# A change to a kernel

A Trainium2 kernel in Tile. Each change is traced through the code before it is run; then its result is given, and at the end why.

## The inputs

From the reference program:

~~~python
D_MODEL = 1024
BATCH = 1
SEQ = 256
DEPTH = 2
CHUNK = 64
HEAD_DIM = 64
N_HEADS = D_MODEL // HEAD_DIM
DECAY_LORA = 64
AAA_LORA = 64
GATE_LORA = 128
GN_EPS = 64e-5
RMS_EPS = 1e-6
Q_BLOCK = 128
D_FF = 3584
N_EXPERTS = 8
TOP_K = 2
MOE_ROW_BLOCK = 256
N_A = (DEPTH + 1) // 2
N_B = DEPTH // 2
kernel_name = 'hybrid_rwkv7_fox_moe_trunk'
_drawn_inputs = setup_inputs
def setup_inputs(seed: int = 0) -> dict:
    key = jax.random.key(seed)
    ks = iter(jax.random.split(key, 40))
    f32 = jnp.float32
    D, H, N, F, E = D_MODEL, N_HEADS, HEAD_DIM, D_FF, N_EXPERTS
    nrm = lambda shape, s: jax.random.normal(next(ks), shape, f32) * s
    uni = lambda shape, lo, hi: jax.random.uniform(next(ks), shape, f32, lo, hi)
    return {
        'x': nrm((BATCH, SEQ, D), 1.0),
        'norm_g': 1.0 + nrm((DEPTH, 2, D), 0.02),
        'final_g': 1.0 + nrm((D,), 0.02),
        'rwkv_mu': uni((N_A, 6, D), 0.0, 1.0),
        'rwkv_w_rkv': nrm((N_A, 3, D, D), D ** -0.5),
        'rwkv_w0': uni((N_A, D), -5.0, 1.0),
        'rwkv_w1': nrm((N_A, D, DECAY_LORA), D ** -0.5),
        'rwkv_w2': nrm((N_A, DECAY_LORA, D), 0.5 * DECAY_LORA ** -0.5),
        'rwkv_a0': nrm((N_A, D), 0.1),
        'rwkv_a1': nrm((N_A, D, AAA_LORA), D ** -0.5),
        'rwkv_a2': nrm((N_A, AAA_LORA, D), 0.5 * AAA_LORA ** -0.5),
        'rwkv_g1': nrm((N_A, D, GATE_LORA), D ** -0.5),
        'rwkv_g2': nrm((N_A, GATE_LORA, D), GATE_LORA ** -0.5),
        'rwkv_k_k': 0.85 + nrm((N_A, D), 0.02),
        'rwkv_k_a': 1.0 + nrm((N_A, D), 0.02),
        'rwkv_r_k': nrm((N_A, H, N), 0.1),
        'rwkv_gn_g': 1.0 + nrm((N_A, D), 0.02),
        'rwkv_gn_b': nrm((N_A, D), 0.02),
        'rwkv_w_o': nrm((N_A, D, D), D ** -0.5),
        'fox_w_in': nrm((N_B, D, 4 * D + H), D ** -0.5),
        'fox_b_f': uni((N_B, H), 1.0, 4.0),
        'fox_q_gain': 1.0 + nrm((N_B, N), 0.02),
        'fox_k_gain': 1.0 + nrm((N_B, N), 0.02),
        'fox_w_o': nrm((N_B, D, D), D ** -0.5),
        'ffn_w_gu': nrm((N_A, D, 2 * F), D ** -0.5),
        'ffn_w_down': nrm((N_A, F, D), F ** -0.5),
        'moe_w_router': nrm((N_B, D, E), D ** -0.5),
        'moe_w_gu': nrm((N_B, E, D, 2 * F), D ** -0.5),
        'moe_w_down': nrm((N_B, E, F, D), F ** -0.5),
    }
def setup_inputs(seed=0):
    import zlib
    import numpy as np
    out = dict(_drawn_inputs(seed))
    spreads = {}
    factors = {'final_g': 2.779,
     'rwkv_k_k': 3.128,
     'rwkv_gn_b': 3.929,
     'fox_q_gain': 8.0,
     'fox_k_gain': 4.17}
    for name, (base, spread) in spreads.items():
        noise = np.random.default_rng([zlib.crc32(name.encode()), seed]).standard_normal(out[name].shape)
        drawn = base * np.exp(spread * noise) if base else spread * noise
        out[name] = __import__('jax').numpy.asarray(drawn.astype(out[name].dtype))
    for name, factor in factors.items():
        out[name] = (out[name] * factor).astype(out[name].dtype)
    return out
~~~

## The kernel

This version passes the check below. Parts that the changes do not touch are left out, as marked.

~~~python
import math
from contextlib import ExitStack
import numpy as np
import concourse.bass as bass
import concourse.tile as tile
from concourse import mybir
from concourse._compat import with_exitstack
F32 = mybir.dt.float32
F32R = mybir.dt.float32r
I32 = mybir.dt.int32
AF = mybir.ActivationFunctionType
ALU = mybir.AluOpType
# ... lines 13 to 15 left out
D = 1024
# ... lines 17 to 20 left out
E = 8
KB = D // 128
# ... lines 23 to 38 left out
    after={'v': 'r'},
# ... lines 40 to 56 left out
for _n, _w in (("ident", 128), ("tri_in", 128), ("tri_ex", 128), ("gmask", 128), ("cind", 2), ("odd16", 1),
# ... lines 58 to 64 left out
def make_consts():
# ... lines 66 to 71 left out
    same = (p // 64) == (j // 64)
    put("ident", p == j)
# ... lines 74 to 91 left out
def tile_trunk(ctx: ExitStack, tc: tile.TileContext, x, norm_g, final_g, mu, w_rkv, w0, w1, w2, a0, a1, a2,
               g1, g2, k_k, k_a, r_k, gn_g, gn_b, w_o, f_w_in, f_bf, f_qg, f_kg, f_wo, ff_gu, ff_dn,
               m_wr, m_gu, m_dn, cst, out, stages=("rwkv", "ffn", "fox", "moe", "fin")):
    nc = tc.nc
    cpool = ctx.enter_context(tc.tile_pool(name="cpool", bufs=1))
    spool = ctx.enter_context(tc.tile_pool(name="spool", bufs=2))
    psum = ctx.enter_context(tc.tile_pool(name="psum", bufs=8, space=PSUM))
    dpool = ctx.enter_context(tc.tile_pool(name="dpool", bufs=1, space=DRAM))
    def ps(name="ps"):
        return psum.tile([128, 512], F32, name=name, tag="ps")
    res = [cpool.tile([128, D], F32, name=f"res{t}") for t in range(2)]
    nc.sync.dma_start(res[0], x[0, 0:128, :])
# ... lines 104 to 108 left out
    def cc(n, lo=0, hi=None, parts=slice(0, 128)):
        a, b = _C[n]
        for rng, t in ctile.items():
            if rng[0] <= a and b <= rng[1]:
                return t[parts, a - rng[0] + lo:(b if hi is None else a + hi) - rng[0]]
        raise KeyError(n)
    nc.sync.dma_start(res[1], x[0, 128:256, :])
    load_consts(cpool, C_RWKV)
    ident = cc("ident")
# ... lines 118 to 121 left out
    NV = 12
    vstack = ExitStack()
    vstack.enter_context(tc.using_default_side("right"))
    vrow = vstack.enter_context(tc.tile_pool(name="vrowp", bufs=1)).tile([NV, D], F32, name="vrow")
# ... lines 126 to 129 left out
    vt = cpool.tile([128, KB, NV], F32, name="vt")
    pv = ps("pv")
    for k in range(KB):
        nc.tensor.transpose(pv[:, k * NV:(k + 1) * NV], vrow[:, k * 128:(k + 1) * 128], ident[:NV, :NV])
    nc.vector.tensor_copy(vt, pv[:, :KB * NV].rearrange("p (k v) -> p k v", v=NV))
    vstack.close()
    def vcol(row, k):
        return vt[:, k, row:row + 1]
    kpn = lambda w: w.rearrange("(k p) n -> p k n", p=128)
    class Weights:
# ... lines 140 to 144 left out
        def load(self):
            while self.free and self.nd < len(self.specs):
# ... lines 147 to 150 left out
                self.raw.append((t, pool))
# ... lines 152 to 161 left out
        def split_next(self):
# ... lines 163 to 165 left out
            self.out.append(hl)
            self.nsp += 1
            if pool is not self.once:
                self.free.append(pool)
# ... lines 170 to 176 left out
    def split(src, hi, lo):
        nc.scalar.copy(hi, src)
        nc.vector.tensor_tensor(lo, src, hi.bitcast(F32), ALU.subtract)
    def mm3(o, lh, ll, rh, rl, first, last):
        nc.tensor.matmul(o, lh, rh, start=first, stop=False)
        nc.tensor.matmul(o, lh, rl, start=False, stop=False)
        nc.tensor.matmul(o, ll, rh, start=False, stop=last)
    def mm3s(o, wh, wl, xh, xl, first, last):
        nc.tensor.matmul(o, wh, xh, start=first, stop=False)
        nc.tensor.matmul(o, wh, xl, start=False, stop=False)
        nc.tensor.matmul(o, wl, xh, start=False, stop=last)
    def rms_stats(t):
        ss = spool.tile([128, 2], F32, name="ss", tag="ss", bufs=4)
        for i in range(2):
            nc.scalar.activation(ps("junk"), res[t][:, i * 512:(i + 1) * 512], AF.Square, accum_out=ss[:, i:i + 1])
        rs = spool.tile([128, 1], F32, name="rs", tag="rs", bufs=4)
        nc.vector.tensor_scalar(rs, ss[:, 1:2], 1.0 / D, RMS_EPS, ALU.mult, ALU.add)
        nc.scalar.activation(rs, ss[:, 0:1], AF.Sqrt, bias=rs, scale=1.0 / D)
        nc.vector.reciprocal(rs, rs)
        return rs
    def rms_T(uT, grow, t):
        n = KB // len(uT)
        rs = rms_stats(t)
        for hf in range(2):
            xn = spool.tile([128, 512], F32, name="xn", tag="xn")
            nc.scalar.activation(xn, res[t][:, hf * 512:(hf + 1) * 512], AF.Copy, scale=rs)
            p = ps("ptr")
            for j in range(4):
                nc.tensor.transpose(p[:, j * 128:(j + 1) * 128], xn[:, j * 128:(j + 1) * 128], ident)
            for i in range(4 // n):
                k = hf * 4 + i * n
                nc.vector.tensor_tensor(
                    uT[k // n][:, :, t * 128:(t + 1) * 128],
                    p[:, i * n * 128:(i + 1) * n * 128].rearrange("p (j t) -> p j t", t=128),
                    vt[:, k:k + n, grow:grow + 1].to_broadcast([128, n, 128]), ALU.mult)
    class Norm:
        def __init__(self, grow, u32, uh=None, ul=None):
            self.grow, self.u32, self.uh, self.ul = grow, u32, uh, ul
            self.rs, self.ss, self.late = [None] * 2, {}, []
        def stat(self, t, hf):
            if hf == 0 and t not in self.ss:
                self.ss[t] = spool.tile([128, 2], F32, name="ss", tag="ss", bufs=4)
            nc.scalar.activation(ps("junk"), res[t][:, hf * 512:(hf + 1) * 512], AF.Square,
                                 accum_out=self.ss[t][:, hf:hf + 1])
        def scale(self, t):
            if self.rs[t] is None:
                self.rs[t] = spool.tile([128, 1], F32, name="rs", tag="rs", bufs=4)
            rs, ss = self.rs[t], self.ss[t]
            nc.vector.tensor_scalar(rs, ss[:, 1:2], 1.0 / D, RMS_EPS, ALU.mult, ALU.add)
            nc.scalar.activation(rs, ss[:, 0:1], AF.Sqrt, bias=rs, scale=1.0 / D)
            nc.vector.reciprocal(rs, rs)
        def rows(self, t, hf):
            ts = slice(t * 128, (t + 1) * 128)
            p = ps("ptr")
            for j in range(4):
                k = hf * 4 + j
                nc.tensor.transpose(p[:, j * 128:(j + 1) * 128], res[t][:, k * 128:(k + 1) * 128], ident)
            u = self.u32[hf][:, :, ts]
            nc.vector.tensor_tensor(u, p.rearrange("p (j t) -> p j t", t=128),
                                    vt[:, hf * 4:hf * 4 + 4, self.grow:self.grow + 1].to_broadcast([128, 4, 128]),
                                    ALU.mult)
            if self.uh is not None:
                split(u, self.uh[hf][:, :, ts], self.ul[hf][:, :, ts])
        def added(self, t, hf):
            self.flush()
            self.late.append((t, hf))
        def flush(self):
            for t, hf in self.late:
                with tc.high_priority(offset=AHEAD):
                    self.rows(t, hf)
                    self.stat(t, hf)
                    if hf == 1:
                        self.scale(t)
            self.late = []
        def all(self):
            for t in range(2):
                for hf in range(2):
                    self.added(t, hf)
            self.flush()
        def across(self, pool):
            p = ps("prs")
            for t in range(2):
                nc.tensor.matmul(p[:, t * 128:(t + 1) * 128], self.rs[t].to_broadcast([128, 128]), ident,
                                 start=True, stop=True)
            rsb = pool.tile([128, T], F32, name="rsb")
            nc.vector.tensor_copy(rsb, p[:, 0:T])
# ... lines 263 to 266 left out
    def add_res(t, nh, p):
        cs = slice(nh * 512, (nh + 1) * 512)
        with tc.high_priority(offset=AHEAD):
            nc.vector.tensor_tensor(res[t][:, cs], res[t][:, cs], p, ALU.add)
    def out_proj_part(pw, W, k0, a, lhs, norm=None):
        ws = [W.get() for _ in range(2)]
        for t in range(2):
            for nh in range(2):
# ... lines 275 to 277 left out
                if k0 + a == KB:
                    add_res(t, nh, pw[t][nh])
                    norm.added(t, nh)
# ... lines 281 to 287 left out
    def ffn_specs():
        sp = []
        for c in range(7):
            for gu in range(2):
                for kh in range(2):
                    n0 = gu * F + c * 512
                    sp.append((kpn(ff_gu[0])[:, kh * 4:kh * 4 + 4, n0:n0 + 512], (4, 512)))
        return sp + [(dn_view(ff_dn[0])[c], (2, D)) for c in range(14)]
    def fox_specs():
# ... lines 297 to 299 left out
        for c in range(4):
            n0 = 3 * D + c * 256
            sp.append((kpn(f_w_in[0])[:, :, n0:n0 + 256], (8, 256)))
        return sp + op_specs(f_wo[0], 4)
    CH = [(0, 1024), (1024, 1024), (2048, 1024), (3072, 512)]
    def expert_specs(wg, wd):
        sp = []
        for n0, w in CH:
            a = 2048 // w
            for gu in range(2):
                for i in range(KB // a):
                    sp.append((kpn(wg)[:, i * a:(i + 1) * a, gu * F + n0:gu * F + n0 + w], (a, w)))
        dn = dn_view(wd)
        return sp + [(dn[c], (2, D)) for c in range(14)]
    def rwkv():
        es = ExitStack()
        qpool = es.enter_context(tc.tile_pool(name="rq", bufs=8))
        xpool = es.enter_context(tc.tile_pool(name="rx", bufs=2))
        mpool = es.enter_context(tc.tile_pool(name="rm", bufs=2))
        wsp = es.enter_context(tc.tile_pool(name="rws", bufs=OPT["sb"]))
        upool = es.enter_context(tc.tile_pool(name="ru", bufs=OPT["nu"]))
        lpool = es.enter_context(tc.tile_pool(name="rl", bufs=2))
        wraw = es.enter_context(tc.tile_pool(name="rwr", bufs=4))
        U2 = lambda shape, name, dt=F32: upool.tile(shape, dt, name=name, tag="u")
        h3 = lambda a: a.rearrange("p (h d) -> p h d", d=HD)
        half = lambda c: slice(64 * (c % 2), 64 * (c % 2) + 64)
# ... lines 326 to 332 left out
        def free(n, kind):
            stock[kind].extend([now[0]] * n)
# ... lines 335 to 338 left out
        def weave(parts):
# ... lines 340 to 353 left out
            while live:
                best = None
                for it in list(live):
                    while it[3] is not None and it[3][0] in "WBUQ":
# ... lines 358 to 370 left out
                    if it[3] is None:
# ... lines 372 to 381 left out
                    if best is None or t < best[0] - OPT["slack"]:
                        best = t, it
                if best is None:
                    assert it[3] is None, ["no part can go on", {k: len(v) for k, v in stock.items()},
# ... lines 386 to 395 left out
                else:
                    end = t + (pe_cost(t, cost, 1.0 if weight is None else weight) if eng == "P" else cost)
# ... lines 398 to 408 left out
        hw = lpool.tile([65, T], F32, name="hw", bufs=1)
        ha = lpool.tile([65, T], F32, name="ha", bufs=1)
        hg = lpool.tile([128, T], F32, name="hg", bufs=1)
        nc.gpsimd.memset(hw[64:65, :], 1.0)
        nc.gpsimd.memset(ha[64:65, :], 1.0)
        def lora_w(parts, name):
            w = qpool.tile([128, KB, 128], F32, name=name, tag="Q")
            wm = qpool.tile([128, KB, 128], F32, name=name + "m", tag="Q")
            for src, n, c0, m in parts:
                nc.scalar.dma_start(w[:, :, c0:c0 + m], kpn(src))
                nc.vector.tensor_tensor(wm[:, :, c0:c0 + m], w[:, :, c0:c0 + m],
                                        vt[:, :, 4 + n:5 + n].to_broadcast([128, KB, m]), ALU.mult)
# ... lines 421 to 432 left out
        def lora_wa():
            yield "B", 1
            p = []
            yield from lora1(lwa, p.append)
# ... lines 437 to 443 left out
        def lora_g():
# ... lines 445 to 447 left out
            yield from lora1(lg, p.append)
# ... lines 449 to 512 left out
        def weights():
            ns = []
            for i, key in enumerate(wkey):
# ... lines 516 to 522 left out
                ns.append(i)
# ... lines 524 to 532 left out
        def mm(o, x, w, first, last):
            if w[1] is None:
# ... lines 535 to 539 left out
        def project():
            for n, (key, nh) in enumerate(OPT["proj"]):
                yield "B", 2
                pp = [ps("pp") for _ in range(2)]
                for i in range(4):
                    yield "W", ("w", n * 4 + i), ("x", key, i)
                    x = xs[key, i]
                    for t in range(2):
                        yield "P", 1.72 if x[1] is None else 1.3
                        for j in range(2):
                            sl = (slice(None), j, slice(t * 128, t * 128 + 128))
                            mm(pp[t], [None if a is None else a[sl] for a in x],
                               [None if a is None else a[:, j, :] for a in wts[n * 4 + i]],
# ... lines 553 to 556 left out
                    if last(2, "x", key, i) and (key != "k" or i % 2 == 1):
                        free(1 if x[1] is None else 2, "Q" if key == "k" else "U")
# ... lines 559 to 580 left out
        def bonus(nh, t):
# ... lines 582 to 584 left out
            nc.gpsimd.tensor_tensor(h3(v), h3(v), bsum[nh, t][:, :, None].to_broadcast([128, 8, HD]), ALU.mult)
# ... lines 586 to 591 left out
        def decay_w(nh):
# ... lines 593 to 595 left out
            cs = slice(nh * 512, (nh + 1) * 512)
            w2s, a2s = U2([65, 512], "w2s"), U2([65, 512], "a2s")
            yield "D", (0.4, 0.05, 0.4, 0.05, 0.73, 0.73, 0.73)
            nc.scalar.dma_start(w2s[0:64, :], w2[0][:, cs])
            nc.scalar.dma_start(w2s[64:65, :], w0[:, cs])
            nc.scalar.dma_start(a2s[0:64, :], a2[0][:, cs])
            nc.scalar.dma_start(a2s[64:65, :], a0[:, cs])
# ... lines 603 to 606 left out
            Mab[nh] = mpool.tile([64, 4, 8, 64], F32, name="Mab")
            nhc[nh] = w2s, a2s, kkb, kab, rkb
            mark("dw", nh)
        def operands(nh, t):
# ... lines 611 to 613 left out
            ts = slice(t * 128, (t + 1) * 128)
# ... lines 615 to 649 left out
            nc.scalar.activation(sq, kk, AF.Square)
# ... lines 651 to 664 left out
            nc.vector.tensor_tensor(h3(kk), h3(kk), rn[:, :, None].to_broadcast([128, 8, HD]), ALU.mult)
# ... lines 666 to 696 left out
            bsum[nh, t] = lpool.tile([128, 8], F32, name="bs", tag=f"bs{nh}{t}", bufs=1)
# ... lines 698 to 700 left out
        def transposed(nh, t, src, o):
# ... lines 702 to 704 left out
            for j in range(4):
                js = slice(j * 128, (j + 1) * 128)
                nc.tensor.transpose(pa[:, js], src[:, js], ident)
# ... lines 708 to 713 left out
        def bkt(nh, t):
            yield "W", ("BK", nh, t)
            for c in (2 * t, 2 * t + 1):
# ... lines 717 to 719 left out
                for j in range(4):
                    js = slice(j * 128, (j + 1) * 128)
                    nc.tensor.transpose(pb[:, js], BK[nh, c][:, js], ident)
# ... lines 723 to 729 left out
        def grams(nh, t):
            for c in (2 * t, 2 * t + 1):
# ... lines 732 to 734 left out
                for par in range(2):
# ... lines 736 to 743 left out
                    h4 = slice(par * 4, par * 4 + 4)
                    for r0, t0, t1, dst in ((0, 0, 64, Mab[nh][:, c, h4, :]), (0, 64, 128, Mrb[nh, c][:, h4, :]),
                                            (64, 0, 128, q[64:128, :, c % 2, :])):
                        yield "V", cost_v(4 * (t1 - t0))
                        mk = cc("gmask", t0, t1, parts=slice(r0, r0 + 64))
                        nc.vector.tensor_tensor(dst, pg3[r0:r0 + 64, :, t0:t1],
                                                mk[:, None, :].to_broadcast([64, 4, t1 - t0]), ALU.mult)
# ... lines 751 to 753 left out
        def solve(nh):
# ... lines 755 to 757 left out
            rows = lambda b: slice(32 * b, 32 * b + 32)
# ... lines 759 to 767 left out
            pr = [slice(0, 64), slice(64, 128)]
# ... lines 769 to 774 left out
            for s in range(1, 31):
                n, w = (s + 1) // 2, 31 - s
                yield "V", 0.25 + 2 * n * w / 960
                tm = lpool.tile([128, 128], F32, name="tm", tag="tm", bufs=2)
                tm = tm[:, 0:n * w].rearrange("p (a b) -> p a b", b=w)
                nc.vector.tensor_tensor(tm, W[:, 0:n, s:s + 1].to_broadcast([128, n, w]),
                                        U[:, s:s + 1, s + 1:32].to_broadcast([128, n, w]), ALU.mult)
# ... lines 782 to 797 left out
            for hf in range(2):
                hq = slice(16 * hf, 16 * hf + 16)
# ... lines 800 to 808 left out
                for j in range(16):
                    nc.tensor.matmul(pB[0:32, j * 32:(j + 1) * 32], m2[rows(0), 16 * hf + j, rows(1)], x11[:, j, :],
# ... lines 811 to 814 left out
                for j in range(16):
                    nc.tensor.matmul(pW[0:32, j * 32:(j + 1) * 32], bsb[:, j, :], w22[:, 16 * hf + j, :],
# ... lines 817 to 821 left out
                for c in (2 * hf, 2 * hf + 1):
                    mark("solve", nh, c)
        def chain(nh, par):
            g3 = lambda a: h3(a)[:, par:8:2, :]
            yield "W", ("v", nh)
            for c in range(4):
# ... lines 828 to 837 left out
                PCb = PC[nh][:, par:8:2, c:c + 1].to_broadcast([64, 4, 64])
# ... lines 839 to 844 left out
                if c < 3:
                    yield "G", cost_g(256), "i"
                    sp = lpool.tile([64, 4, 64], F32, name="sp", tag="sp", bufs=3)
                    nc.gpsimd.tensor_tensor(sp, g3(v)[0:64], PCb, ALU.mult)
                yield "A", cost_a(256)
                rh = lpool.tile([64, 256], F32, name="rh", tag="rh", bufs=3)
# ... lines 851 to 858 left out
                if c < 3:
# ... lines 860 to 866 left out
                    tmp = lpool.tile([64, 4, 64], F32, name="st", tag="st", bufs=2)
# ... lines 868 to 880 left out
        def gates(nh):
# ... lines 882 to 902 left out
        def finish(nh, t):
            yield "W", ("chain", nh, 0, 2 * t + 1), ("chain", nh, 1, 2 * t + 1), ("gate", nh), ("bonus", nh, t)
            y = yt[nh, t]
            yield "U", 4
            st = lpool.tile([128, 16], F32, name="gst", tag="gst", bufs=3)
            mean, rstd = st[:, 0:8], st[:, 8:16]
            yield "V", 2 * cost_v(512) + 0.07
            nc.vector.tensor_reduce(mean, h3(y), AX.X, ALU.add)
            nc.vector.tensor_scalar(mean, mean, 1.0 / HD, None, ALU.mult)
            nc.vector.tensor_tensor(h3(y), h3(y), mean[:, :, None].to_broadcast([128, 8, HD]), ALU.subtract)
            yield "A", cost_a(512)
            sq = U2([128, 512], "ysq")
            nc.scalar.activation(sq, y, AF.Square)
            yield "V", cost_v(512), "i"
            nc.vector.tensor_tensor(y, y, gnb[nh], ALU.mult)
            yield "V", cost_v(512)
            nc.vector.tensor_reduce(rstd, h3(sq), AX.X, ALU.add)
            yield "A", 0.2, "q"
            nc.scalar.activation(rstd, rstd, AF.Sqrt, bias=epsr[:, 0:1], scale=1.0 / HD)
            yield "V", 0.07 + 2 * cost_v(512)
            nc.vector.reciprocal(rstd, rstd)
            nc.vector.tensor_tensor(h3(y), h3(y), rstd[:, :, None].to_broadcast([128, 8, HD]), ALU.mult)
            nc.vector.tensor_tensor(y, y, vsb[nh, t], ALU.add)
            yield "B", 1
            yield "P", 0.44
            p = ps("pz")
            ts = slice(t * 128, (t + 1) * 128)
            for j in range(4):
                nc.tensor.transpose(p[:, j * 128:(j + 1) * 128], y[:, j * 128:(j + 1) * 128], ident)
            yield "V", 0.85
            z = U2([128, 4, 128], "z")
            for j in range(4):
                nc.vector.scalar_tensor_tensor(z[:, j, :], p[:, j * 128:(j + 1) * 128], vcol(10, nh * 4 + j),
                                               gT[nh, j // 2][:, j % 2, ts], ALU.add, ALU.mult)
            free(1, "B")
            zh[nh, t] = U2([128, 4, 128], f"zh{nh}{t}", F32R)
            zl[nh, t] = U2([128, 4, 128], f"zl{nh}{t}", F32R)
            yield "A", cost_a(512)
            nc.scalar.copy(zh[nh, t], z)
            yield "V", cost_v(512)
            nc.vector.tensor_tensor(zl[nh, t], z, zh[nh, t].bitcast(F32), ALU.subtract)
            free(6 if last(2, "fin", nh) else 4, "U")
            mark("fin", nh, t)
        def outp():
            pw = None
            n = len(wkey) - 8
            for i in range(0, 8, 2):
                if i % 4 == 0:
                    yield "W", ("fin", i // 4, 0), ("fin", i // 4, 1)
                if pw is None:
# ... lines 953 to 972 left out
        parts = dict(c00=chain(0, 0), c01=chain(0, 1), c10=chain(1, 0), c11=chain(1, 1), s0=solve(0), s1=solve(1),
                     d=diff(), h=lora_wa(), hg=lora_g(), xk=mixed("k", 1), xr=mixed("r", 0), xv=mixed("v", 2),
                     w=weights(), L=loads(), F=project(), ev=evacuate(), O=outp(),
                     g0=gates(0), g1=gates(1), D0=decay_w(0), D1=decay_w(1))
        for nh in range(2):
            for t in range(2):
                parts.update({f"o{nh}{t}": operands(nh, t), f"b{nh}{t}": bkt(nh, t), f"m{nh}{t}": grams(nh, t),
                              f"f{nh}{t}": finish(nh, t), f"v{nh}{t}": bonus(nh, t)})
# ... lines 981 to 984 left out
    def ffn(W, npool, next_norm):
        es = ExitStack()
        pool = es.enter_context(tc.tile_pool(name="ff", bufs=1, reuse_waits="tile"))
        W.split_ahead()
        norm = Norm(1, *norm_tiles(npool))
        norm.all()
        uh, ul = norm.uh, norm.ul
        rot = es.enter_context(tc.tile_pool(name="ffr", bufs=2, reuse_waits="tile"))
# ... lines 993 to 995 left out
        for c in range(7):
            pgu = [[ps("pgu") for _ in range(2)] for _ in range(2)]
            for gu in range(2):
                ws = [W.get() for _ in range(2)]
                for t in range(2):
                    ts = slice(t * 128, (t + 1) * 128)
# ... lines 1002 to 1009 left out
            for t in range(2):
                sg = spool.tile([128, 512], F32, name="sg", tag="xn")
                nc.scalar.activation(sg, pgu[0][t], AF.Silu, scale=norm.rs[t])
                hm = rot.tile([128, 512], F32, name="hm")
                nc.vector.scalar_tensor_tensor(hm, pgu[1][t], norm.rs[t], sg, ALU.mult, ALU.mult)
                def transposes(c=c, t=t, hm=hm):
                    p = ps("pht")
                    for j in range(4):
                        nc.tensor.transpose(p[:, j * 128:(j + 1) * 128], hm[:, j * 128:(j + 1) * 128], ident)
                    ts = slice(t * 128, (t + 1) * 128)
                    split(p.rearrange("p (j t) -> p j t", j=4), hh[c][:, :, ts], hl[c][:, :, ts])
                late.append(transposes)
        acc = [[ps("acc") for _ in range(2)] for _ in range(2)]
        norm2 = next_norm()
        for cs_ in [[c] for c in range(12)] + [[12, 13]]:
            ws = {c: W.get() for c in cs_}
            for t in range(2):
                ts = slice(t * 128, (t + 1) * 128)
                for nh in range(2):
                    ns = slice(nh * 512, (nh + 1) * 512)
# ... lines 1030 to 1043 left out
    def fox(W, npool, norm, norm2):
        es = ExitStack()
        pool = es.enter_context(tc.tile_pool(name="fx", bufs=1, reuse_waits="tile"))
        rot = es.enter_context(tc.tile_pool(name="fxr", bufs=2, reuse_waits="tile"))
# ... lines 1048 to 1052 left out
        gains = pool.tile([64, 2], F32, name="gains")
        nc.gpsimd.dma_start(gains[:, 0:1], f_qg.rearrange("o d -> d o"))
        nc.gpsimd.dma_start(gains[:, 1:2], f_kg.rearrange("o d -> d o"))
        nc.gpsimd.tensor_scalar(gains[:, 0:1], gains[:, 0:1], HD ** -0.5, None, ALU.mult)
        u32, uh, ul = norm.u32, norm.uh, norm.ul
        rs = norm.rs
# ... lines 1059 to 1062 left out
        def forget():
            for t in range(2):
# ... lines 1065 to 1070 left out
                nc.vector.scalar_tensor_tensor(z, p[:, 0:H], rs[t], bfb, ALU.mult, ALU.add)
# ... lines 1072 to 1086 left out
        def tokmajor(sink):
            pp = [ps("pp") for _ in range(2)]
            ws = [W.get() for _ in range(2)]
            for t in range(2):
                ts = slice(t * 128, (t + 1) * 128)
# ... lines 1092 to 1096 left out
        def qk_norm(t, pp):
            sq = ps("sq")
            nc.scalar.activation(sq, pp, AF.Square, scale=rs[t])
# ... lines 1100 to 1103 left out
            nc.vector.tensor_scalar(rq, rq, rs[t], None, ALU.mult)
            qn = rot.tile([128, 512], F32, name="qn", tag="qn", bufs=4)
            nc.vector.tensor_tensor(h3(qn), h3(pp), rq[:, :, None].to_broadcast([128, 8, HD]), ALU.mult)
            return qn
        def qk_T(dst, gi, nh, qns):
            for t in range(2):
                p = ps("pqt")
                for j in range(4):
                    nc.tensor.transpose(p[:, j * 128:(j + 1) * 128], qns[t][:, j * 128:(j + 1) * 128], ident)
                for par in range(2):
                    h0 = nh * 8 + par
                    nc.scalar.activation(dst[0:64, h0:h0 + 7:2, t * 128:(t + 1) * 128],
                                         p[par * 64:par * 64 + 64, :].rearrange("p (h t) -> p h t", t=128), AF.Copy,
                                         scale=gains[:, gi:gi + 1])
# ... lines 1118 to 1121 left out
        def og():
            wh, wl = W.get()
            p = ps("pog")
            for fb in range(2):
                fs = slice(fb * 128, (fb + 1) * 128)
# ... lines 1127 to 1130 left out
            nc.vector.tensor_tensor(s, p.rearrange("p (a t) -> p a t", a=2),
                                    rsb[:, None, :].to_broadcast([128, 2, T]), ALU.mult)
            nc.scalar.activation(s, s, AF.Tanh, scale=0.5)
            ogs.append(s)
        S, ST, PO = {}, {}, {}
        def scores(h):
# ... lines 1137 to 1139 left out
            s = S[h] = rot.tile([128, 384], F32, name="s", tag="qn", bufs=4)
            m = rot.tile([128, 4], F32, name="m", tag="m", bufs=4)
            for i, (a, b) in enumerate(((0, 128), (128, 384))):
                mk = cc("amask", 128, 256) if i == 0 else cc("amask")
                nc.vector.tensor_tensor_reduce(out=s[:, a:b], in0=pS[:, a:b], in1=mk, scale=1.0, scalar=-3e38,
                                               op0=ALU.add, op1=ALU.max, accum_out=m[:, i:i + 1])
            nc.vector.tensor_scalar(m[:, 0:2], m[:, 0:2], -1.0, None, ALU.mult)
            for i, (a, b) in enumerate(((0, 128), (128, 384))):
                nc.scalar.activation(s[:, a:b], s[:, a:b], AF.Exp, bias=m[:, i:i + 1], accum_out=m[:, 2 + i:3 + i])
# ... lines 1149 to 1151 left out
        def probT(h):
            s = S.pop(h)
            pT = ps("pT")
            for j in range(3):
                nc.tensor.transpose(pT[:, j * 128:(j + 1) * 128], s[:, j * 128:(j + 1) * 128], ident)
            ST[h] = rot.tile([128, 384], F32, name="sT", tag="sT", bufs=3)
            nc.scalar.copy(ST[h], pT[:, 0:384])
        def values(h):
# ... lines 1160 to 1163 left out
            hs, r = slice(h * 64, (h + 1) * 64), slice(hx * 64, hx * 64 + 64)
            nc.tensor.matmul(po[r, 0:T], vtm[0][:, hs], sT[:, 0:256], start=True, stop=False)
            nc.tensor.matmul(po[r, 128:T], vtm[1][:, hs], sT[:, 256:384], start=False, stop=True)
            if hx == 1:
                of = rot.tile([128, T], F32, name="of")
                nc.vector.scalar_tensor_tensor(of, ogs[pair // 2][:, pair % 2, :], 1.0, po[:, 0:T], ALU.add, ALU.mult)
                if pair % 4 == 0:
                    oh[pair // 4] = npool.tile([128, 4, T], F32R, name=f"oh{pair // 4}", tag=f"u32{pair // 4}")
                split(of, oh[pair // 4][:, pair % 4, :], ol[pair // 4][:, pair % 4, :])
        pend = None
        for gi, dst in ((1, kT), (0, qT)):
            for nh in range(2):
                qns = tokmajor(qk_norm)
                if pend is None:
                    forget()
                else:
                    if gi == 1:
                        cumul()
                        rsb = norm.across(pool)
                    qk_T(*pend)
                pend = (dst, gi, nh, qns)
        for nh in range(2):
            tokmajor(lambda t, pp: nc.scalar.activation(vtm[t][:, nh * 512:(nh + 1) * 512], pp, AF.Copy, scale=rs[t]))
            if nh == 0:
                qk_T(*pend)
        pw = None
        for step in range(H + 3):
            if step < H:
                scores(step)
            if step % 2 == 0 and step < 8:
                og()
            if 2 <= step < H + 2:
                probT(step - 2)
            if 3 <= step:
                values(step - 3)
            if step == 12:
                norm2.u32 = [npool.tile([128, 4, T], F32, name=f"mu32{i}", tag=f"ul{i}") for i in range(2)]
                pw = [[ps("pwo") for _ in range(2)] for _ in range(2)]
                out_proj_part(pw, W, 0, 4, lambda k, t: (oh[0][:, k % 4, t * 128:(t + 1) * 128],
                                                         ol[0][:, k % 4, t * 128:(t + 1) * 128]))
        out_proj_part(pw, W, 4, 4, lambda k, t: (oh[1][:, k % 4, t * 128:(t + 1) * 128],
# ... lines 1205 to 1211 stand in the diff
        W.more(hpool, 3, once=True)
        W.more(mob, NRB)
        pool = es.enter_context(tc.tile_pool(name="mo", bufs=1, reuse_waits="tile"))
        gate = pool.tile([128, 2, E], F32, name="gate")
        pos = pool.tile([128, 2, E], F32, name="pos")
        rot = es.enter_context(tc.tile_pool(name="mor", bufs=2, reuse_waits="tile"))
        small = lambda shape, name: pool.tile(shape, F32, name=name)
        prep = ExitStack()
        prep.enter_context(tc.high_priority(offset=AHEAD))
        lg, rk = small([128, 2, E], "lg"), small([128, 2, E], "rk")
        m1, m2, sel, tm = (small([128, 2, E], n) for n in ("m1", "m2", "sel", "tmE"))
        vv = small([128, 4, 2], "vv")
        B4 = [128, E, E]
        for t in range(2):
            p = ps("plg")
            for k in range(KB):
                nc.tensor.matmul(p[:, 0:E], norm.u32[k // 4][:, k % 4, t * 128:(t + 1) * 128], wr[:, k, :],
                                 start=(k == 0), stop=(k == KB - 1))
            nc.vector.tensor_scalar(lg[:, t, :], p[:, 0:E], norm.rs[t], None, ALU.mult)
            other = lg[:, t, None, :].to_broadcast(B4)
            mine = lg[:, t, :, None].to_broadcast(B4)
            gt, eq = (spool.tile([128, 512], F32, name=n, tag="xn")[:, 0:E * E].rearrange("p (a b) -> p a b", a=E)
                      for n in ("gt", "eq"))
            nc.vector.tensor_tensor(eq, other, mine, ALU.is_equal)
            nc.vector.tensor_tensor(eq, eq, cc("tie").rearrange("p (a b) -> p a b", a=E), ALU.mult)
            nc.vector.tensor_tensor(gt, other, mine, ALU.is_gt)
            nc.vector.tensor_tensor(gt, gt, eq, ALU.add)
            nc.vector.tensor_reduce(rk[:, t, :], gt, AX.X, ALU.add)
            nc.vector.tensor_scalar(sel[:, t, :], rk[:, t, :], 1.5, None, ALU.is_lt)
        p = ps("pp0")
        nc.tensor.matmul(p[:, 0:E], cc("tri_strict"), sel[:, 0, :], start=True, stop=True)
        nc.tensor.matmul(p[:, E:2 * E], cc("ones"), sel[:, 0, :], start=True, stop=False)
        nc.tensor.matmul(p[:, E:2 * E], cc("tri_strict"), sel[:, 1, :], start=False, stop=True)
        nc.vector.scalar_tensor_tensor(pos, p[:, 0:2 * E].rearrange("p (t e) -> p t e", e=E), 1.0, sel,
                                       ALU.add, ALU.mult)
        nc.vector.tensor_scalar(pos, pos, 1.0, None, ALU.subtract)
        uh, ul = ([npool.tile([128, D], F32R, name=f"m{n}{t}", tag=f"{n}{t}") for t in range(2)] for n in ("uh", "ul"))
        for hf in range(2):
            cs = slice(hf * 512, (hf + 1) * 512)
            p = ps("pgb")
            for j in range(4):
                nc.tensor.matmul(p[:, j * 128:(j + 1) * 128],
                                 vt[:, hf * 4 + j, 3:4].to_broadcast([128, 128]), ident, start=True, stop=True)
            for t in range(2):
                u = spool.tile([128, 512], F32, name="mu_", tag="xn")
                nc.vector.scalar_tensor_tensor(u, res[t][:, cs], norm.rs[t], p, ALU.mult, ALU.mult)
                split(u, uh[t][:, cs], ul[t][:, cs])
        def gates():
# ... lines 1260 to 1270 left out
            nc.vector.tensor_tensor(gate, m1, vv[:, 3, :, None].to_broadcast([128, 2, E]), ALU.mult)
            nc.vector.tensor_tensor(tm, m2, vv[:, 2, :, None].to_broadcast([128, 2, E]), ALU.mult)
            nc.vector.tensor_tensor(gate, gate, tm, ALU.add)
        p = ps("pcn")
        for t in range(2):
            nc.tensor.matmul(p[:, 0:E], cc("ones"), sel[:, t, :], start=(t == 0), stop=(t == 1))
        cnti = pool.tile([1, E], I32, name="cnti")
        nc.vector.tensor_copy(cnti, p[0:1, 0:E])
        short = small([128, E], "short")
        nc.vector.tensor_scalar(short, p[:, 0:E], 64.5, None, ALU.is_lt)
        fold = pool.tile([128, 128], F32R, name="fold")
        nc.vector.tensor_copy(fold[:, 0:127:2], ident[:, 1:128:2])
        nc.vector.tensor_scalar(fold[:, 1:128:2], ident[:, 1:128:2], 0.0, None, ALU.mult)
        evens = ident.rearrange("p (s a) -> p a s", a=2)
        slots = pool.tile([128, 2, 128], F32, name="slots")
        prep.close()
        def gather(pcols, shorts):
            n = len(pcols)
            ohs = npool.tile([128, 2, 2, 2, 128], F32R, name="ohs", tag="u320")
# ... lines 1290 to 1295 left out
            g = rot.tile([128, KB, 2, 128, 2], F32R, name="xg", bufs=1)
# ... lines 1297 to 1307 left out
            for i in range(n):
                for t in range(2):
                    nc.tensor.transpose(po[:, (i * 2 + t) * 128:(i * 2 + t + 1) * 128], ohs[:, 1, t, i, :].bitcast(F32),
                                        ident)
# ... lines 1312 to 1316 left out
        def pair(W, many, blocks, lhs, out, arms, todo):
            ws = [W.get() for _ in range(2)]
            def passes(short):
# ... lines 1320 to 1327 left out
                for f in arms:
                    f(short)
            if many is None:
                passes(False)
            else:
                with tc.If(many > 64) as arm:
                    passes(False)
                with arm.Else():
                    passes(True)
            for f in todo:
                f()
        def folded(p, b):
            gc = npool.tile([128, 512], F32R, name="gc", tag=f"u32{b}")
            nc.scalar.copy(gc, p)
            return lambda short: short and mm(p, fold, gc, last=True)
        def up_chunk(c, W, g, i, many, todo, arms):
            n0, w = CH[c]
            nb, a = w // 512, 2048 // w
            todo, arms = list(todo), list(arms)
            pgu, sgs, pht = [], [], []
            def first_half():
                for b in range(nb):
                    sg = spool.tile([128, 512], F32, name="sg", tag="xn")
                    nc.scalar.activation(sg, pgu[0][b], AF.Silu)
                    sgs.append(sg)
# ... lines 1353 to 1355 left out
            def transposes(is_short):
                pht[:] = pht or [ps("pht") for _ in range(nb)]
                for b in range(nb):
                    for j in range(4):
# ... lines 1360 to 1362 left out
                        else:
                            nc.tensor.transpose(o, x, ident)
# ... lines 1365 to 1368 left out
            for gu in range(2):
                p = [ps("pgu") for _ in range(nb)]
                pgu.append(p)
                for q in range(KB // a // 2):
                    blocks = [(ti, j, (q * 2 + ti) * a + j) for ti in range(2) for j in range(a)]
                    pair(W, many, blocks, lambda k: g[:, k, i], p, arms.pop(0) if arms else [],
                         ([first_half] if gu == 1 and q == 0 else []) + (todo.pop(0) if todo else []))
                arms = [[folded(x, b) for b, x in enumerate(p)] + (arms.pop(0) if arms else [])]
            return [[second_half], [parts]], [arms[0], [transposes]]
        def down(W, many, todo, arms):
            acc = [ps("acc") for _ in range(2)]
            todo, arms = list(todo), list(arms)
            for q in range(7):
                blocks = [(ti, j, (q * 2 + ti) * 2 + j) for ti in range(2) for j in range(2)]
                pair(W, many, blocks, lambda f: hidden(f // 4)[:, f % 4], acc, arms.pop(0) if arms else [],
                     todo.pop(0) if todo else [])
            return acc
        def scatter(acc, ohT, i, gcol):
            y = [npool.tile([128, 2, 512], F32R, name="y", tag=f"u32{nh}") for nh in range(2)]
            for nh in range(2):
                split(acc[nh], y[nh][:, 0], y[nh][:, 1])
            for t in range(2):
                for nh in range(2):
                    cs = slice(nh * 512, (nh + 1) * 512)
                    p = ps("psc")
                    nc.tensor.matmul(p, ohT[:, i, t, :], y[nh][:, 0], start=True, stop=False)
                    nc.tensor.matmul(p, ohT[:, i, t, :], y[nh][:, 1], start=False, stop=True)
                    nc.vector.scalar_tensor_tensor(res[t][:, cs], p, gcol(t), res[t][:, cs], ALU.mult, ALU.add)
        hx = []
        def hidden(c):
            while len(hx) <= c:
                t = (hpool if hx else pool).tile([128, 2, 4, 128, 2], F32R, name="hx", tag="raw" if hx else "hx")
                hx.extend((t[:, 0], t[:, 1]))
            return hx[c]
        def most():
            mx = pool.tile([128, 1], F32, name="mx")
            nc.vector.tensor_reduce(mx, pos.rearrange("p t e -> p (t e)"), AX.X, ALU.max)
            p = ps("pmx")
            nc.tensor.transpose(p[0:1, 0:128], mx, ident)
            mi = pool.tile([1, 1], F32, name="mi")
            nc.vector.tensor_reduce(mi, p[0:1, 0:128], AX.X, ALU.max)
            mii = pool.tile([1, 1], I32, name="mii")
            nc.vector.tensor_copy(mii, mi)
            return nc.values_load(mii, min_val=0, max_val=T - 1)
        ec = pool.tile([128, 1], F32, name="ec")
        nc.gpsimd.memset(ec, 0.0)
# ... lines 1415 to 1421 stand in the diff
                todo, arms = up_chunk(c, W, g[1], e % 2, many, todo, arms)
# ... lines 1423 to 1428 stand in the diff
            if e == 0:
                top = most()
        for fs in todo:
# ... lines 1432 to 1439 stand in the diff
                pg = rot.tile([128, 2, 2], F32, name="pg")
                for t in range(2):
                    nc.vector.tensor_scalar(pick[:, t, :], cc("iota", 0, E), ec, None, ALU.is_equal)
                for i, src in ((0, pos), (1, gate)):
                    nc.vector.tensor_tensor(prod, pick, src, ALU.mult)
                    nc.vector.tensor_reduce(pg[:, i, :], prod, AX.X, ALU.add)
                nc.vector.tensor_scalar(ec, ec, 1.0, None, ALU.add)
                nc.vector.tensor_scalar(pg[:, 0, :], pg[:, 0, :], 128.0, None, ALU.subtract)
                g = gather([lambda t: pg[:, 0, t:t + 1]], [cc("iota", 0, 1)])
                dyn = lambda w: w[0, bass.ds(e, 1)].rearrange("o d n -> (o d) n")
                W2 = Weights([wraw] * NRA + [mob] * NRB, W.sp, expert_specs(dyn(m_gu), dyn(m_dn)), 2)
                todo, arms = [], []
# ... lines 1452 to 1458 stand in the diff
            rwkv()
    wes = ExitStack()
    tpool = lambda name, bufs: tc.tile_pool(name=name, bufs=bufs, reuse_waits="tile")
    fpool = wes.enter_context(tpool("fn", 1))
    wraw = wes.enter_context(tpool("wraw", NRA))
    specs = []
    if "ffn" in stages:
        specs += ffn_specs()
    if "fox" in stages:
        specs += fox_specs()
    if "moe" in stages:
        for e in range(E):
            specs += expert_specs(m_gu[0, e], m_dn[0, e])
    wsp = [wes.enter_context(tpool("wsph", NWH)), wes.enter_context(tpool("wspl", NWL))]
    W = Weights([wraw] * NRA, wsp, specs, 2)
    W.load()
    mpool = wes.enter_context(tpool("mn", 1))
    wr = mpool.tile([128, KB, E], F32, name="wr")
# ... lines 1477 to 1488 stand in the diff
        norm_fox = ffn(W, fpool, next_norm)
    else:
        norm_fox = next_norm()
        norm_fox.all()
    if "fox" in stages:
        fox(W, fpool, norm_fox, norm_moe)
    else:
# ... lines 1496 to 1522 stand in the diff
        'moe_w_router', 'moe_w_gu', 'moe_w_down']
_OUTS = [((1, 256, 1024), 'float32')]
def kernel(**inputs):
    import numpy as _np
    import concourse.bacc as _bacc
    import concourse.tile as _tile
    from concourse import mybir as _mybir
    from concourse.bass_utils import run_bass_kernel_spmd as _run
    nc = _bacc.Bacc("TRN2", target_bir_lowering=False, num_devices=1)
    arrays, args = {}, []
    for name in _INS + ['consts']:
        a = make_consts() if name == 'consts' else _np.ascontiguousarray(inputs[name])
        arrays[f"in_{name}_dram"] = a
        args.append(nc.dram_tensor(f"in_{name}_dram", a.shape, _mybir.dt.from_np(a.dtype), kind="ExternalInput").ap())
    for i, (shape, dtype) in enumerate(_OUTS):
        dt = _mybir.dt.from_np(_np.dtype(dtype))
        args.append(nc.dram_tensor(f"out_{i}_dram", shape, dt, kind="ExternalOutput").ap())
    with _tile.TileContext(nc) as tc:
        tile_trunk(tc, *args)
    r = _run(nc, [arrays], core_ids=[0])
    return r.results[0]["out_0_dram"]
~~~

## The check

Each version is built for the chip and then run in the instruction-level simulator with its race detector on. The run must end, and the outputs must be finite and agree with the reference within bounds. A version can fail by a data race, a semaphore race, a deadlock, NaN or inf, wrong values, a read of memory that it has not written, or a refusal by the build. The simulator fills memory that was never written with NaN and refuses most reads of bytes that still belong to an earlier tile. Tile gives a tile its slot at its first write; tiles of one tag take their slots in the order in which the code first writes them, while other ready work may be reordered; a deadlock over slots is found when the kernel is built. The race detector takes semaphore waits and drains, with what follows from them, as order. Queue order serves between TensorE's matmuls and transposes, except in the row-tile case below; on another engine it does not order a compute instruction's write after an earlier compute instruction's read, whatever the distance. It also counts as data races, when nothing orders them, two engines on one PSUM bank and 32-partition quadrant, reads included; two matmuls from different row tiles of one tiling mode into one bank and quadrant; and two Pool instructions in which different Q7 cores both read or both write the same 16 partitions, the cores being counted from each operand's start partition. A wait on an engine's compute instruction covers its earlier compute instructions. Most reads of SBUF or PSUM bytes last written under another tensor's name are refused, padding included.

## Change 1, to the kernel above

~~~diff
--- before.py
+++ after.py
@@ -1205,7 +1205,7 @@
                                                  ol[1][:, k % 4, t * 128:(t + 1) * 128]), norm2)
         norm2.flush()
         es.close()
-    def moe(W, npool, mpool, norm, last_stats):
+    def moe(W, npool, mpool, norm, last_gains, finish):
         es = ExitStack()
         mob = es.enter_context(tc.tile_pool(name="mob", bufs=NRB, reuse_waits="tile"))
         hpool = es.enter_context(tc.tile_pool(name="mhp", bufs=3, reuse_waits="tile"))
@@ -1415,7 +1415,7 @@
         pcol = lambda e: lambda t: pos[:, t, e:e + 1]
         with tc.high_priority(offset=AHEAD):
             g = gather([pcol(0), pcol(1)], [short[:, 0:1], short[:, 1:2]])
-        todo, arms = [[gates]], []
+        todo, arms, gains = [[gates]], [], []
         for e in range(E):
             many = nc.values_load(cnti[0:1, e:e + 1], engines=(mybir.EngineType.PE,), min_val=0, max_val=T)
             for c in range(len(CH)):
@@ -1423,6 +1423,8 @@
             nxt = {}
             if e % 2 == 1 and e + 1 < E:
                 todo.append([lambda: nxt.update(g=gather([pcol(e + 1), pcol(e + 2)], [short[:, e + 1:e + 2], short[:, e + 2:e + 3]]))])
+            if e == E - 1:
+                todo += [[], [lambda: gains.extend(last_gains())]]
             acc = down(W, many, todo, arms)
             todo, arms = [[lambda acc=acc, o=g[0], e=e: scatter(acc, o, e % 2, lambda t: gate[:, t, e:e + 1])]], []
             g = nxt.get("g", g)
@@ -1432,8 +1434,9 @@
             for f in fs:
                 f()
         nc.scalar.activation(small([128, 1], "pre"), acc[1][:, 0:1], AF.Sqrt, bias=epsq, scale=0.0)
-        last_stats()
-        with tc.If(top > 127):
+        with tc.If(top < 128) as arm:
+            finish(gains)
+        with arm.Else():
             with tc.For_i(0, E, 1) as e:
                 pick = rot.tile([128, 2, E], F32, name="pick")
                 prod = rot.tile([128, 2, E], F32, name="prod")
@@ -1452,7 +1455,7 @@
                 for c in range(len(CH)):
                     todo, arms = up_chunk(c, W2, g[1], 0, None, todo, arms)
                 scatter(down(W2, None, todo, arms), g[0], 0, lambda t: pg[:, 1, t:t + 1])
-            last_stats()
+            finish(gains)
         es.close()
     if "rwkv" in stages:
         with tc.manual_schedule():
@@ -1477,12 +1480,28 @@
     load_consts(mpool, C_MOE)
     nc.gpsimd.dma_start(wr, kpn(m_wr[0]))
     fin = Norm(None, None)
-    def last_stats():
+    def last_gains():
+        ps_ = []
         if "fin" in stages:
-            for t in range(2):
+            for hf in range(2):
+                p = ps("pfg")
+                for j in range(4):
+                    nc.tensor.matmul(p[:, j * 128:(j + 1) * 128],
+                                     vt[:, hf * 4 + j, 11:12].to_broadcast([128, 128]), ident, start=True, stop=True)
+                ps_.append(p)
+        return ps_
+    def finish(gains):
+        for t in range(2):
+            if "fin" in stages:
                 for hf in range(2):
                     fin.stat(t, hf)
                 fin.scale(t)
+            for hf in range(2):
+                cs = slice(hf * 512, (hf + 1) * 512)
+                o = res[t][:, cs]
+                if "fin" in stages:
+                    nc.vector.scalar_tensor_tensor(o, o, fin.rs[t], gains[hf], ALU.mult, ALU.mult)
+                nc.sync.dma_start(out[0, t * 128:(t + 1) * 128, cs], o)
     norm_moe = Norm(3, None)
     next_norm = lambda: Norm(2, *norm_tiles(fpool))
     if "ffn" in stages:
@@ -1496,27 +1515,10 @@
         norm_moe.u32 = [fpool.tile([128, 4, T], F32, name=f"mu32{i}", tag=f"ul{i}") for i in range(2)]
         norm_moe.all()
     if "moe" in stages:
-        moe(W, fpool, mpool, norm_moe, last_stats)
+        moe(W, fpool, mpool, norm_moe, last_gains, finish)
     if "moe" not in stages:
-        last_stats()
+        finish(last_gains())
     wes.close()
-    if "fin" in stages:
-        gains = []
-        for hf in range(2):
-            p = ps("pfg")
-            for j in range(4):
-                nc.tensor.matmul(p[:, j * 128:(j + 1) * 128],
-                                 vt[:, hf * 4 + j, 11:12].to_broadcast([128, 128]), ident, start=True, stop=True)
-            gains.append(p)
-    opool = ctx.enter_context(tc.tile_pool(name="out", bufs=4))
-    for t in range(2):
-        for hf in range(2):
-            cs = slice(hf * 512, (hf + 1) * 512)
-            o = res[t][:, cs]
-            if "fin" in stages:
-                o = opool.tile([128, 512], F32, name="o")
-                nc.vector.scalar_tensor_tensor(o, res[t][:, cs], fin.rs[t], gains[hf], ALU.mult, ALU.mult)
-            nc.sync.dma_start(out[0, t * 128:(t + 1) * 128, cs], o)
 _INS = ['x', 'norm_g', 'final_g', 'rwkv_mu', 'rwkv_w_rkv', 'rwkv_w0', 'rwkv_w1', 'rwkv_w2', 'rwkv_a0', 'rwkv_a1',
         'rwkv_a2', 'rwkv_g1', 'rwkv_g2', 'rwkv_k_k', 'rwkv_k_a', 'rwkv_r_k', 'rwkv_gn_g', 'rwkv_gn_b', 'rwkv_w_o',
         'fox_w_in', 'fox_b_f', 'fox_q_gain', 'fox_k_gain', 'fox_w_o', 'ffn_w_gu', 'ffn_w_down',
~~~

### Trace

**1. The diff, hunk by hunk.**
- `def moe(...)`: the parameter `last_stats` becomes `last_gains, finish`.
- `todo, arms, gains = [[gates]], [], []`: a Python list for two PSUM tiles.
- At `e == E - 1`: two entries are appended to `todo`; the second calls `last_gains()`, which takes two tiles of tag `ps` (8 slots of one bank).
- After the experts: the unconditional `last_stats()` goes. `If(top > 127)` becomes `If(top < 128)` with `finish(gains)`, and `Else` holds the old loop.
- At the end of the Else arm: `finish(gains)` in place of `last_stats()`.
- `last_gains` holds the moved matmuls. `finish` does stats, scale, an in-place multiply into `res[t]`, and the DMA to `out`.
- The calls are renamed, and the tail with `opool` is removed.

**2. When do the gains run?** For e = 7, `up_chunk` with c = 3 returns `[[second_half], [parts]]` as `todo`. The gather entry needs `e + 1 < E`; 8 < 8 is false, so nothing is added there. After the new line, `todo = [[second_half], [parts], [], [gains]]`. `down` runs q = 0..6 and pops one entry each time: second_half, parts, the empty list, gains at q = 3, then nothing. Four entries fit in seven trips, so none is dropped. `pair` runs `for f in todo: f()` after the `If`/`Else` of `many`, so the matmuls are issued on every path. The names inside the list are filled before `finish(gains)` is traced.

**3. PSUM banks during the last `down`.** Are two slots free at q = 3? `acc` holds 2 from q = 0. The last chunk has w = 512, so nb = 1: one `pgu` for gu = 1 is open until `second_half` at q = 0, and one `pht` runs from the arms of q = 1 to `parts` at q = 1. By code order, only `acc` is held at q = 3. Even with the older ones still draining, the total is 2 + 1 + 1 = 4, plus 2 gains = 6 of 8. Those readers are traced before the gains and wait for nothing in them. No slot cycle arises.

**4. Do the gain matmuls disturb the open accumulation in `acc`?** They sit between `acc` passes with `start=True`. The Trainium skill's page on PSUM says a first matmul clears the bits of its own 2 KiB bank only. Each gain tile is `[128, 512]` F32, a whole bank, and live tiles have separate banks. Within one gain bank, four starts each clear the bits, but each block is a single finished matmul, so nothing later accumulates there. Column 11 of `vt` lies within NV = 12 and was written long ago by the `tensor_copy` of `pv`. `ident` is in `cpool`. The operand shapes are those of the removed tail.

**5. After `down`.** `scatter` uses `psc` one at a time, four in all: acc 2 + gains 2 + up to four `psc` = 8, and each `psc` is freed by a Vector instruction that does not depend on later slots. Then `pre` reads `acc[1]`, which ends `acc`. `finish` takes four `junk` tiles, each released after one Square. The gains stay until the last multiply.

**6. Does the Else loop still fit with two banks held?** First trip: `gather` runs with only the gains held; some of its lines are left out. Chunk 0: `pgu` for gu = 0 takes 2. For gu = 1 it takes 2 more, and `first_half` frees the first pair. Chunk 1 opens 2 while the previous gu = 1 pair is still held, making 4; `second_half` at q = 0 frees 2; `pht` takes 2 at q = 1 and `parts` frees them. Then gu = 1 takes 2. Counting slow releases, 6 + 2 gains = 8. Chunk 3 with nb = 1 needs fewer. `down` holds `acc` 2, the last pair at most, and `pht`. The last trip is the same. The gathers of the main loop run amid a `down` with `acc` held, so the gather by itself already worked with two banks taken. The count closes at 8.

**7. The condition.** `top` is an integer, so `top > 127` is the complement of `top < 128`; the polarity is right. `top` comes from `values_load(mii, ...)` without an engine list, unlike `many`, which names PE only. The arms use ACT, DVE, PE, Pool and SP, as the old conditional arm also used several engines. `arm.Else()` directly follows the If, as required. With 256 rows, two choices and eight experts, the mean load is 64, so the If arm is the probable path.

**8. Tiles created inside one arm and reused in the other.** `stat` has `if hf == 0 and t not in self.ss`, and `scale` has `if self.rs[t] is None`. Previously the first call stood outside the conditional; now it is traced inside the If arm, and the Else arm reuses those tiles. Could the Else path read something unwritten? In the Else arm, Square on hf = 0 and hf = 1 writes both columns of `ss[t]` before `tensor_scalar` reads column 1, and `rs` is written before the Sqrt reads it. So every path writes before it reads, under the same tile name. A tile first written in one arm and used again in the other already occurs in `pht[:] = pht or [...]`, although only PE writes there. The old users of those four slots of `ss` and `rs` ended well before: the fin tiles come after the moe norm, whose `rs` was last read in the preparation. How the scheduler carries a slot over arms on ACT and DVE is not shown; the If arm, which first writes them, does not depend on it.

**9. The in-place result.** `scalar_tensor_tensor(o, o, fin.rs[t], gains[hf], mult, mult)` computes (res·rs)·gain. One tensor input is PSUM and one is SBUF, which VectorE allows, and `rs` is a `[128, 1]` scalar. Input and output are exactly the same elements. Does it spoil the statistics? Both `stat(t, 0)` and `stat(t, 1)` and `scale(t)` are traced before the first overwrite of `res[t]`, so the ACT read precedes the DVE write by a tracked dependency. t = 1 uses `res[1]` alone. Nothing reads `res` later except the DMA, which reads `o` after the write by the tracked dependency.

**10. The other reads of `res` and the output.** The last `scatter` adds into `res` before the conditional, in `for fs in todo`. In the Else arm, all loop scatters precede `finish`. The arms exclude one another, so `res` is scaled once. Each arm writes four `[128, 512]` blocks covering `out` fully. The old separate `o` tiles go with `opool`.

**11. PSUM engine conflicts.** DVE reads a gain bank long after PE wrote it, through a tracked dependency. `junk` is written by ACT in another bank. No two engines share a bank without an order between them.

**12. Weighing.** No fault was found. The riskiest new access is the cross-arm use of `fin.ss` and `fin.rs`, closed by `accum_out=self.ss[t][:, hf:hf + 1]` rewriting both columns in each arm. Next is the tight 8-bank count of the Else loop, which fits. The forecast is that the version passes, with a remaining possibility that the build stumbles over tiles or banks across the arms.

Verdict before the run: it passes the check (chance of passing: 79 in 100).

### Result

The version deadlocked.

~~~text
DeadlockException: Deadlock detected!
Tile pgx_16042 (needed by I-16012, BassTileLoopBlock from kernel.py::1440) is waiting for a slot of tag 'ps' of pool 'psum' (bufs=8); only 2 of that tag's slots are held (by pfg_15812, pfg_15817), but this control-flow block can't start until as many are free as its body uses.
If the tiles on a line above must be live at the same time, raise bufs= for their tag or give some of them another tag.
  line 1542, in kernel: with _tile.TileContext(nc) as tc:
~~~

## Trying a fix

The message says that the loop block of `For_i` needs a slot for `pgx`, while `pfg_15812` and `pfg_15817` hold two of the eight `ps` slots. Those are the two gain tiles that `todo += [[], [lambda: gains.extend(last_gains())]]` writes during the last `down`. Their last readers are in the two calls of `finish(gains)`, and the second one follows the loop, so the loop cannot start until they free slots, and they are freed only after it. Only six slots remain, fewer than the body claims at its start. Counting momentary use does not help. One repair is to leave no gain tile live across the loop. Keeping the early tiles for the first arm alone would probably hold them across the whole conditional, and an SBUF copy needs unprinted room. Each arm can make its own gains.

~~~diff
--- before.py
+++ after.py
@@ -1416,5 +1416,5 @@
         with tc.high_priority(offset=AHEAD):
             g = gather([pcol(0), pcol(1)], [short[:, 0:1], short[:, 1:2]])
-        todo, arms, gains = [[gates]], [], []
+        todo, arms = [[gates]], []
         for e in range(E):
             many = nc.values_load(cnti[0:1, e:e + 1], engines=(mybir.EngineType.PE,), min_val=0, max_val=T)
@@ -1424,6 +1424,4 @@
             if e % 2 == 1 and e + 1 < E:
                 todo.append([lambda: nxt.update(g=gather([pcol(e + 1), pcol(e + 2)], [short[:, e + 1:e + 2], short[:, e + 2:e + 3]]))])
-            if e == E - 1:
-                todo += [[], [lambda: gains.extend(last_gains())]]
             acc = down(W, many, todo, arms)
             todo, arms = [[lambda acc=acc, o=g[0], e=e: scatter(acc, o, e % 2, lambda t: gate[:, t, e:e + 1])]], []
@@ -1436,5 +1434,5 @@
         nc.scalar.activation(small([128, 1], "pre"), acc[1][:, 0:1], AF.Sqrt, bias=epsq, scale=0.0)
         with tc.If(top < 128) as arm:
-            finish(gains)
+            finish(last_gains())
         with arm.Else():
             with tc.For_i(0, E, 1) as e:
@@ -1456,5 +1454,5 @@
                     todo, arms = up_chunk(c, W2, g[1], 0, None, todo, arms)
                 scatter(down(W2, None, todo, arms), g[0], 0, lambda t: pg[:, 1, t:t + 1])
-            finish(gains)
+            finish(last_gains())
         es.close()
     if "rwkv" in stages:
~~~

No `pfg` tile exists before the conditional or during the loop, so all eight slots can be free for the loop. The `finish` of each arm then uses two gain tiles and four `junk` tiles, six in all. The final multiply and the output stay in the arms. The remaining risk is a hidden second fault: `fin.ss` and `fin.rs` are first written in one arm and reused in the other. `pht` already crosses arms in that way, so a pass is likely. Chance of passing: 83 in 100.

The patched version passed the check.

The run confirms that the build and the whole check pass once no gain tile is live across the loop; the patched version was not run on a chip. The patch cures the fault for the check. It gives up issuing the gain matmuls during the last `down`; the in-arm statistics, in-place multiply and output stay. No run tested keeping the early tiles for the first arm, or an SBUF copy.

## Why change 1 failed

The deciding rule comes from the message: a control-flow block "can't start until as many are free as its body uses". A tile held from before the block until after it, and not used in it, therefore takes a slot from that count, however short each inner use is. The kernel before the change was protected because it built `pfg` after `wes.close()`, behind the whole conditional, and left all `ps` slots to the loop.

On a chip. The build stops while the instructions are being ordered, so no program exists and nothing reaches a chip.

The trace in hindsight. Step 6 went wrong. It asked whether the Else loop fits "with two banks held", counted tiles live at once as in straight-line code, and closed with "6 + 2 gains = 8" and "The count closes at 8". It assumed that the loop takes slots one by one as its tiles come up, and did not ask what the block claims on entry.

Its comparison with the gathers of the main loop, amid a `down` holding `acc`, did not settle this either: a Python loop is no control-flow block. The printed code showed the danger: `gains` is written before `tc.If` and read after `tc.For_i`, and in between stands a body drawing many `ps` tiles from `bufs=8`, while the passing kernel carried no `ps` tile across that loop. Step 12 named the tight count as a risk, but repeated the error in "which fits" and ranked the reuse of `fin.ss` and `fin.rs` above it. That reuse across the arms is still in the patched version, which passed.

To carry over. When a change makes a tile live across a Tile loop or conditional block whose body uses only tiles of that tag first written inside it, set the slots still free against all the slots of that tag that the block's body uses on entry, not against the peak of tiles live at one moment inside it.
